# A change to a kernel

A Trainium2 kernel in Tile. Each change is traced through the code before it is run; then its result is given, and at the end why.

## The inputs

From the reference program:

~~~python
D_MODEL = 1024
BATCH = 1
SEQ = 1024
DEPTH = 1
MIX_WIDTH = D_MODEL
HEAD_DIM = 64
N_HEADS = (MIX_WIDTH // 2) // HEAD_DIM
N_KV_HEADS = 2
ATTN_WIDTH = N_HEADS * HEAD_DIM
KV_WIDTH = N_KV_HEADS * HEAD_DIM
CONV_CH = MIX_WIDTH - ATTN_WIDTH
CONV_GROUPS = CONV_CH // HEAD_DIM
CONV_W = 31
IN_WIDTH = ATTN_WIDTH + 2 * KV_WIDTH + 2 * CONV_CH
Q_BLOCK = 128
GRID_W = 64
ROPE_THETA = 10000.0
ROPE_AXIS_DIM = HEAD_DIM // 2
N_KEYS = 128
N_EXPERTS = N_KEYS * N_KEYS
PEER_HEADS = 8
PEER_DQ = 256
PEER_TOPK = 16
TOKEN_CHUNK = 128
EPS = 1e-6
kernel_name = "hybrid_conv_gqa_peer_encoder"
_drawn_inputs = setup_inputs
def setup_inputs(seed: int = 0) -> dict:
    key = jax.random.key(seed)
    ks = jax.random.split(key, 16)
    f32 = jnp.float32
    nrm = lambda k, shp, sc: jax.random.normal(k, shp, f32) * sc
    return {
        "x": nrm(ks[0], (BATCH, SEQ, D_MODEL), 1.0),
        "norm1_g": 1.0 + nrm(ks[1], (D_MODEL,), 0.02),
        "w_in": nrm(ks[2], (D_MODEL, IN_WIDTH), D_MODEL ** -0.5),
        "q_norm_g": 1.0 + nrm(ks[3], (HEAD_DIM,), 0.02),
        "k_norm_g": 1.0 + nrm(ks[4], (HEAD_DIM,), 0.02),
        "conv_dw": nrm(ks[5], (CONV_W, 1, CONV_CH), CONV_W ** -0.5),
        "conv_b": nrm(ks[6], (CONV_CH,), 0.01),
        "conv_ln_g": 1.0 + nrm(ks[7], (CONV_CH,), 0.02),
        "conv_ln_b": nrm(ks[8], (CONV_CH,), 0.01),
        "w_out": nrm(ks[9], (MIX_WIDTH, D_MODEL), MIX_WIDTH ** -0.5),
        "norm2_g": 1.0 + nrm(ks[10], (D_MODEL,), 0.02),
        "peer_wq": nrm(ks[11], (D_MODEL, PEER_HEADS * PEER_DQ), D_MODEL ** -0.5),
        "peer_keys": nrm(ks[12], (2, N_KEYS, PEER_DQ // 2), (PEER_DQ // 2) ** -0.5),
        "peer_u": nrm(ks[13], (N_EXPERTS, D_MODEL), D_MODEL ** -0.5),
        "peer_v": nrm(ks[14], (N_EXPERTS, D_MODEL), 0.3),
        "final_g": 1.0 + nrm(ks[15], (D_MODEL,), 0.02),
    }
def setup_inputs(seed=0):
    import zlib
    import numpy as np
    out = dict(_drawn_inputs(seed))
    spreads = {}
    factors = {'norm1_g': 3.265,
     'q_norm_g': 8.0,
     'k_norm_g': 8.0,
     'conv_b': 14.269,
     'conv_ln_g': 11.79,
     'conv_ln_b': 23.676,
     'norm2_g': 9.994,
     'final_g': 8.215}
    for name, (base, spread) in spreads.items():
        noise = np.random.default_rng([zlib.crc32(name.encode()), seed]).standard_normal(out[name].shape)
        drawn = base * np.exp(spread * noise) if base else spread * noise
        out[name] = __import__('jax').numpy.asarray(drawn.astype(out[name].dtype))
    for name, factor in factors.items():
        out[name] = (out[name] * factor).astype(out[name].dtype)
    return out
~~~

## The kernel

This version passes the check below. Parts that the changes do not touch are left out, as marked.

~~~python
from contextlib import ExitStack
import numpy as np
import concourse.bass as bass
import concourse.tile as tile
from concourse import mybir
import concourse._compat as _compat
def _warn_once_fixed(msg, *args, **kwargs):
    kwargs.pop("level", None)
_compat.warn_once_per_call_stack = _warn_once_fixed
_compat.log.warn_once_per_call_stack = _warn_once_fixed
try:
    import concourse.bass as _b
    _b.log.warn_once_per_call_stack = _warn_once_fixed
except Exception:
    pass
F32 = mybir.dt.float32
F32R = mybir.dt.float32r
BF = mybir.dt.bfloat16
I32 = mybir.dt.int32
U32 = mybir.dt.uint32
AF = mybir.ActivationFunctionType
ALU = mybir.AluOpType
AX = mybir.AxisListType
PSUM = bass.MemoryType.PSUM
RIGHT = "right"
DRAM = bass.MemoryType.DRAM
P = 128
D = 1024
T = 1024
NT = T // P
DC = D // P
NH = 8
HD = 64
CW = 31
PAD = (CW - 1) // 2
NCT = 4
PH = 8
NK = 128
KK = 16
EPS = 1e-6
NEG = -3.4028234663852886e38
NB = [KK // (a + 1) for a in range(KK)]
NCAND = sum(NB)
NG = 3
TB = 32
GCH = 4
NPERS = 4
K0 = 40
WIN = 2
NVI = 5
KW = 3.5
KB = 1.6
MAN = True
NROW = 5
# ... lines 55 to 60 stand in the diff
    V, A, G, PE, SY = nc.vector, nc.scalar, nc.gpsimd, nc.tensor, nc.sync
    def f(ap):
        return ap.bitcast(F32)
    def bc(ap, n, axis):
        s = list(ap.shape)
        return ap.unsqueeze(axis).to_broadcast(s[:axis] + [n] + s[axis:])
    def row(name):
        a = I[name]
        return bass.AP(tensor=a.tensor, offset=a.offset, ap=[[0, P], [1, a.shape[-1]]])
    def chain(*gens):
        for g_ in gens:
            yield from g_
    const = ctx.enter_context(tc.tile_pool(name="const", bufs=1))
    small = ctx.enter_context(tc.tile_pool(name="small", bufs=4))
    dram = ctx.enter_context(tc.tile_pool(name="dram", bufs=1, space=DRAM))
    ident = const.tile([P, P], F32, name="ident")
    SY.dma_start(ident[:], I["ident"])
    ones = const.tile([P, P], F32, name="ones")
    V.memset(ones[:], 1.0)
    mhalf = const.tile([P, 16], F32, name="mhalf")
    V.memset(mhalf[:], -0.5)
    def rpow(dst, src, n, scale):
        m = small.tile([P, 16], F32, name="rp")
        G.tensor_scalar(m[:, :n], src, scale, EPS, op0=ALU.mult, op1=ALU.add)
        G.tensor_tensor(dst, m[:, :n], mhalf[:, :n], op=ALU.pow)
    def rms_scale(src, junk):
        ss = small.tile([P, 1], F32, name="ss")
        A.activation(junk, src, AF.Square, accum_out=ss[:])
        rs = small.tile([P, 1], F32, name="rs")
        rpow(rs[:], ss[:], 1, 1.0 / D)
        return rs
    def split(hi, lo, src, hi_eng=A, lo_eng=V):
        if hi_eng is A:
            A.copy(hi, src)
        else:
            hi_eng.tensor_copy(hi, src)
        lo_eng.tensor_tensor(lo, src, f(hi), op=ALU.subtract)
    def mm3(ps, ah, al, bh, bl, start, stop):
        PE.matmul(ps, ah, bh, start=start, stop=False)
        PE.matmul(ps, ah, bl, start=False, stop=False)
        PE.matmul(ps, al, bh, start=False, stop=stop)
    with ExitStack() as fr:
        qk = fr.enter_context(tc.tile_pool(name="qk", bufs=1))
        Q = qk.tile([P, NT, NH * HD], F32, name="Q")
        KP = qk.tile([P, 2, T], F32R, name="KP")
        VV = qk.tile([P, NT, 2 * HD], F32, name="VV")
        cw = qk.tile([P, NCT, CW], F32, name="cw")
        cvec = qk.tile([P, 3, NCT], F32, name="cvec")
        y = [qk.tile([P, T], F32, name=f"y{c}") for c in range(NCT)]
# ... lines 110 to 215 stand in the diff
                a = I[nm]
                SY.dma_start(gq[:, 2 * j, :], row(nm))
# ... lines 218 to 288 stand in the diff
            SY.dma_start(dbg["VV"], VV[:])
            for c in range(NCT):
# ... lines 291 to 418 stand in the diff
                if h == NH - 1:
                    rz = small.tile([P, NH], F32, name="rz")
                    V.reciprocal(rz[:], sums_[t][:])
                    mo = b_.tile([P, NH, HD], F32, name="mo", tag="mo", bufs=2)
                    V.tensor_tensor(mo[:], po[:].rearrange("p (h d) -> p h d", d=HD), bc(rz[:], HD, 2), op=ALU.mult)
# ... lines 424 to 442 stand in the diff
    if dbg is not None and "x2" in dbg:
        SY.dma_start(dbg["x2"].rearrange("(t p) d -> p t d", p=P), X[:])
    if dbg is not None and dbg.get("stop") == "front":
        for t in range(NT):
            SY.dma_start(out[t * P:(t + 1) * P, :], X[:, t, :])
        ctx.close()
        return
    ND = NT - NG
    TD = ND * P
    SD = dram.tile([NT, P, 2 * PH, NK], F32, name="SD")
    GD = dram.tile([max(TD // TB, 1), P, NK, TB], F32, name="GD")
    HDm = dram.tile([K0, P, TD], F32, name="HDm")
    HND = dram.tile([max(NG, 1), P, D], F32, name="HND")
    gp = ctx.enter_context(tc.tile_pool(name="gp", bufs=1))
    h_ = ExitStack()
    hp_ = h_.enter_context(tc.tile_pool(name="hnp", bufs=1))
    HN = [hp_.tile([P, DC, TD], F32R, name=f"HN{p}") for p in range(2)]
    u_ = ExitStack()
    tk = u_.enter_context(tc.tile_pool(name="tk", bufs=1))
    up = u_.enter_context(tc.tile_pool(name="up", bufs=1))
    psu = u_.enter_context(tc.tile_pool(name="psU", bufs=1, space=PSUM))
    ge, gg = {}, {}
    iota = tk.tile([P, NK], F32, name="iota")
    SY.dma_start(iota[:], I["iota"])
    keys = up.tile([P, 2, NK], F32, name="keys")
    SY.dma_start(keys[:], I["keysT"])
    HG = [up.tile([P, DC, NG * P], F32R, name=f"HG{p}") for p in range(2)] if NG else None
    def hnorm(t, wp, g2):
        h = wp.tile([P, D], F32, name="hn", tag="hn", bufs=2)
        rs = rms_scale(X[:, t, :], h[:])
        V.scalar_tensor_tensor(h[:], X[:, t, :], rs[:], g2[:], op0=ALU.mult, op1=ALU.mult)
        if t < NG:
            A.dma_start(HND[t], h[:])
        if dbg is not None and "hn" in dbg:
            SY.dma_start(dbg["hn"][t * P:(t + 1) * P, :], h[:])
        dst, o = (HG, t * P) if t < NG else (HN, (t - NG) * P)
        for q4 in range(2):
            pt = psu.tile([P, 4, P], F32, name="ptH", tag="g", bufs=2)
            for j in range(4):
                PE.transpose(pt[:, j, :], h[:, (q4 * 4 + j) * P:(q4 * 4 + j + 1) * P], ident[:])
            split(dst[0][:, q4 * 4:q4 * 4 + 4, o:o + P], dst[1][:, q4 * 4:q4 * 4 + 4, o:o + P], pt[:])
    with tc.tile_pool(name="wp", bufs=1) as wp:
        g2 = wp.tile([P, D], F32, name="g2")
        SY.dma_start(g2[:], row("norm2_g"))
        for t in (*range(NG, NT), *range(NG)):
            hnorm(t, wp, g2)
    gb = u_.enter_context(tc.tile_pool(name="gb", bufs=1))
    cuts = [(a, b) for a, b in (((0, 3), (3, ND - 3)) if ND in (5, 6) else [(a, min(4, ND - a)) for a in range(0, ND, 4)])]
    groups = [(HN, a, NG + a, b) for a, b in cuts] + ([(HG, 0, 0, NG)] if NG else [])
    blocks = [(g, blk) for g in groups for blk in range(2 * PH)]
    wst = {}
    def wload(b):
        if b < len(blocks):
            raw = up.tile([P, DC, P], F32, name="wqr", tag="raw", bufs=2)
            SY.dma_start(raw[:], I["peer_wq"][blocks[b][1]])
            wst["raw", b] = raw
    def wsplit(b):
        if b < len(blocks):
            hi = up.tile([P, DC, P], F32R, name="wqh", tag="uh", bufs=2)
            lo = up.tile([P, DC, P], F32R, name="wql", tag="ul", bufs=2)
            split(hi[:], lo[:], wst.pop(("raw", b))[:], lo_eng=G)
            wst["w", b] = (hi, lo)
    def wmat(b):
        (src, o, t0, n), blk = blocks[b]
        N = n * P
        hi, lo = wst.pop(("w", b))
        pq = psu.tile([P, 2, 512], F32, name="pqT", tag="h", bufs=2)
        for dc in range(DC):
# ... lines 511 to 540 left out
    TT, VI, SS = {}, {}, {}
    def sload(t, hd):
        s_ = tk.tile([P, 2, NK], F32, name="s", tag="s", bufs=3)
        SY.dma_start(s_[:], SD[t, :, 2 * hd:2 * hd + 2, :])
        SS[t, hd] = s_
    def topk1(t, hd):
# ... lines 547 to 550 left out
        s_ = SS.pop((t, hd))
        for half in range(2):
            top16(s_[:, half, :], NK, v[:, half, hd, :], ix[:, half, hd, :])
    def topk2(t):
# ... lines 555 to 558 left out
        cs = tk.tile([P, PH, NCAND], F32, name="cs", tag="cs", bufs=1)
        ci = tk.tile([P, PH, NCAND], F32, name="ci", tag="ci", bufs=1)
        for (dst, src) in ((cs, v), (ci, xf)):
# ... lines 562 to 615 left out
        else:
# ... lines 617 to 621 left out
            pt = psu.tile([P, 3, P], F32, name="ptT", tag="s", bufs=2)
# ... lines 623 to 657 left out
    class Gather:
        def __init__(self):
            self.seq = [(ph, t, k) for t in range(NG) for ph in (0, 1) for k in range(P)]
            self.ni = self.nc = 0
            self.rows = {}
            self.hh, self.aa = {}, {}
# ... lines 664 to 670 left out
        def adv(self, n=1):
            for _ in range(n):
                if self.nc >= len(self.seq):
                    return
                while self.ni < len(self.seq) and self.ni < self.nc + NROW:
                    self.issue()
                ph, t, k = self.seq[self.nc]
                r = self.rows.pop(self.nc)
                self.nc += 1
                if ph == 0:
                    if k == 0:
                        self.h = rp.tile([P, D], F32, name="hng", tag="hng", bufs=1)
                        SY.dma_start(self.h[:], HND[t])
                        self.hh[t] = gp.tile([P, P], F32, name=f"hh{t}")
                    jk = rp.tile([P, D], BF, name="gjk", tag="gjk", bufs=1)
                    V.scalar_tensor_tensor(jk[:], r[:], 1.0, self.h[:], op0=ALU.mult, op1=ALU.mult,
                                           accum_out=self.hh[t][:, k:k + 1])
                    if k == P - 1:
                        aa = gp.tile([P, P], F32, name=f"aa{t}")
                        A.activation(aa[:], self.hh[t][:], AF.Gelu_apprx_tanh)
                        V.tensor_tensor(aa[:], aa[:], gg[t][:], op=ALU.mult)
                        self.aa[t] = aa
                else:
                    V.scalar_tensor_tensor(X[:, t, :], r[:], self.aa[t][:, k:k + 1], X[:, t, :], op0=ALU.mult, op1=ALU.add)
# ... lines 695 to 699 left out
    RAW = {}
    def uload(i, pool, bufs):
        raw = pool.tile([P, DC, P], F32, name="ur", tag="raw", bufs=bufs)
        SY.dma_start(raw[:], I["peer_uT"][i])
        RAW["u", i] = raw
    def usplit(i, pool):
        raw = RAW.pop(("u", i))
# ... lines 707 to 712 left out
        for dc in range(d0, d1):
# ... lines 714 to 734 left out
    def kprefetch():
        n1 = sum(1 for k in klist[:ks["i"]] if k[0] == "1")
# ... lines 737 to 788 left out
    with tc.manual_schedule():
# ... lines 790 to 812 left out
        def ustep():
# ... lines 814 to 816 left out
            sg = ust["seg"]
# ... lines 818 to 848 left out
    rp = ctx.enter_context(tc.tile_pool(name="rp", bufs=1, side=RIGHT))
    with ExitStack() as vs:
        vp = vs.enter_context(tc.tile_pool(name="vp", bufs=1))
        psv = vs.enter_context(tc.tile_pool(name="psV", bufs=1, space=PSUM))
# ... lines 853 to 871 left out
        def vload(i):
            raw = vp.tile([P, D], F32, name="vr", tag="raw", bufs=RB)
            SY.dma_start(raw[:], I["peer_v"][i * P:(i + 1) * P, :])
            RAW["v", i] = raw
        def vsplit(i):
            raw = RAW.pop(("v", i))
# ... lines 878 to 907 left out
        def rotate(w, i):
# ... lines 909 to 913 left out
            pr = psv.tile([P, 512], F32, name="prot", tag="r", bufs=2)
# ... lines 915 to 974 left out
def host_arrays(inputs):
# ... lines 976 to 999 left out
    cs = np.cos(ang.astype(np.float64)).astype(np.float32)
    sn = np.sin(ang.astype(np.float64)).astype(np.float32)
    C = np.concatenate([cs, cs], -1).reshape(T, HD)
    S = np.concatenate([-sn, sn], -1).reshape(T, HD)
# ... lines 1004 to 1016 left out
~~~

## The check

Each version is built for the chip and then run in the instruction-level simulator with its race detector on. The run must end, and the outputs must be finite and agree with the reference within bounds. A version can fail by a data race, a semaphore race, a deadlock, NaN or inf, wrong values, a read of memory that it has not written, or a refusal by the build. The simulator fills memory that was never written with NaN and refuses most reads of bytes that still belong to an earlier tile. Tile gives a tile its slot at its first write; tiles of one tag take their slots in the order in which the code first writes them, while other ready work may be reordered; a deadlock over slots is found when the kernel is built.

## Change 1, to the kernel above

~~~diff
--- before.py
+++ after.py
@@ -55,6 +55,10 @@
 PGAT = 0
 RB = 4
 NACT = 0
+RH = 4
+CP1 = 4
+CP2 = 3
+CV2 = 2
 def peer_block(tc, I, out, dbg=None):
     nc = tc.nc
     ctx = ExitStack()
@@ -110,106 +114,193 @@
         cv = fr.enter_context(tc.tile_pool(name="cv", bufs=4))
         cm_ = fr.enter_context(tc.tile_pool(name="cm", bufs=1))
         hp = [None] * NCT
-        def conv_tile(c):
-            if c < 3:
-                V.tensor_scalar(y[c][:], hp[c][:, 0:T], cw[:, c, 0:1], cvec[:, 0, c:c + 1], op0=ALU.mult, op1=ALU.add)
+        def taps_v(c):
+            V.tensor_scalar(y[c][:], hp[c][:, 0:T], cw[:, c, 0:1], cvec[:, 0, c:c + 1], op0=ALU.mult, op1=ALU.add)
+            yield
+            for w in range(1, CW):
+                V.scalar_tensor_tensor(y[c][:], hp[c][:, w:w + T], cw[:, c, w:w + 1], y[c][:],
+                                       op0=ALU.mult, op1=ALU.add)
                 yield
-                for w in range(1, CW):
-                    V.scalar_tensor_tensor(y[c][:], hp[c][:, w:w + T], cw[:, c, w:w + 1], y[c][:],
-                                           op0=ALU.mult, op1=ALU.add)
+        def taps_p(c):
+            A.activation(y[c][:], hp[c][:, 0:T], AF.Identity, bias=cvec[:, 0, c:c + 1], scale=cw[:, c, 0:1])
+            yield
+            for w in range(1, CW):
+                for o in (0, 512):
+                    m = cm_.tile([P, 512], F32, name="cm", tag="cm", bufs=2)
+                    A.activation(m[:], hp[c][:, w + o:w + o + 512], AF.Copy, scale=cw[:, c, w:w + 1])
+                    G.tensor_tensor(y[c][:, o:o + 512], y[c][:, o:o + 512], m[:], op=ALU.add)
                     yield
-            else:
-                A.activation(y[c][:], hp[c][:, 0:T], AF.Identity, bias=cvec[:, 0, c:c + 1], scale=cw[:, c, 0:1])
-                for w in range(1, CW):
-                    for o in (0, 512):
-                        m = cm_.tile([P, 512], F32, name="cm", tag="cm", bufs=2)
-                        A.activation(m[:], hp[c][:, w + o:w + o + 512], AF.Copy, scale=cw[:, c, w:w + 1])
-                        G.tensor_tensor(y[c][:, o:o + 512], y[c][:, o:o + 512], m[:], op=ALU.add)
-                    yield
-        sides = []
-        class Side:
-            def __init__(self, gen):
-                self.gen, self.done = gen, False
+        class Steps:
+            def __init__(self):
+                self.q = []
+            def add(self, gen):
+                self.q.append(gen)
             def adv(self, n):
-                for _ in range(n):
-                    if not self.done and next(self.gen, "end") == "end":
-                        self.done = True
+                while n > 0 and self.q:
+                    if next(self.q[0], "end") == "end":
+                        self.q.pop(0)
+                    else:
+                        n -= 1
+        ct_v, ct_p = Steps(), Steps()
         with ExitStack() as st:
             a_ = st.enter_context(tc.tile_pool(name="A", bufs=1))
             ps = st.enter_context(tc.tile_pool(name="psA", bufs=2, space=PSUM))
-            g1 = a_.tile([P, D], F32, name="g1")
+            st.enter_context(tc.manual_schedule())
+            g1 = a_.tile([P, D], F32, name="g1", tag="wqkv", bufs=8)
             gq = a_.tile([P, 4, HD], F32, name="gq")
-            HT = [[a_.tile([P, 2, 512], F32R, name=f"HT{p}_{i}", tag="hT", bufs=16) for i in range(8)] for p in range(2)]
+            HT = [[a_.tile([P, 4, 512], F32R, name=f"HT{p}_{i}") for i in range(4)] for p in range(2)]
+            raws = {}
             def hT(p, dc, t0, n):
                 th, o = divmod(t0, 512)
-                return HT[p][th * 4 + dc // 2][:, dc % 2, o:o + n]
-            def prep(t):
-                h = a_.tile([P, D], F32, name="h", tag="h", bufs=2)
-                SY.dma_start(h[:], I["x"][t * P:(t + 1) * P, :])
-                if t == 0:
-                    SY.dma_start(g1[:], row("norm1_g"))
-                jk = a_.tile([P, D], BF, name="jk", tag="jk", bufs=1)
+                return HT[p][th * 2 + dc // 4][:, dc % 4, o:o + n]
+            def load(key):
+                r = a_.tile([P, D], F32, name="h", tag="h", bufs=RH)
+                if key[0] == "x":
+                    SY.dma_start(r[:], I["x"][key[1] * P:(key[1] + 1) * P, :])
+                elif key[0] == "ag":
+                    SY.dma_start(r[:].rearrange("p (c n) -> p c n", c=DC), I["w_ag"][key[1]])
+                else:
+                    SY.dma_start(r[:, :768], I["w_qkv"][:, key[1], :])
+                raws[key] = r
+            order = [("x", 0), ("x", 1), ("ag", 7), ("x", 2), ("ag", 3), ("x", 3), ("x", 4), ("x", 5), ("x", 6), ("x", 7)]
+            order += [("ag", b) for c in (0, 1, 2) for b in (NCT + c, c)]
+            order += [("q", j) for j in range(DC)]
+            ol = dict(i=0)
+            def more(n=1):
+                for _ in range(n):
+                    if ol["i"] < len(order):
+                        load(order[ol["i"]])
+                        ol["i"] += 1
+            def prep_a(t):
+                h = raws[("x", t)]
+                jk = a_.tile([P, D], BF, name="jk", tag="jk", bufs=2)
                 rs = rms_scale(h[:], jk[:])
                 V.scalar_tensor_tensor(h[:], h[:], rs[:], g1[:], op0=ALU.mult, op1=ALU.mult)
+            def prep_b(t):
+                h = raws.pop(("x", t))
+                th, o = divmod(t * P, 512)
                 for q4 in range(2):
                     pt = ps.tile([P, 4, P], F32, name="ptA", tag="t")
                     for j in range(4):
                         dc = q4 * 4 + j
                         PE.transpose(pt[:, j, :], h[:, dc * P:(dc + 1) * P], ident[:])
-                    for j in range(2):
-                        dc = q4 * 4 + 2 * j
-                        th, o = divmod(t * P, 512)
-                        split(HT[0][th * 4 + dc // 2][:, :, o:o + P], HT[1][th * 4 + dc // 2][:, :, o:o + P],
-                              pt[:, 2 * j:2 * j + 2, :])
-            PQ = {}
-            def qkv(t):
-                pq = ps.tile([P, 768], F32, name="pq", tag="big")
+                    split(HT[0][th * 2 + q4][:, :, o:o + P], HT[1][th * 2 + q4][:, :, o:o + P], pt[:])
+                more()
+            WAG, WQ, PA = {}, {}, {}
+            def wsplit_ag(b, lo_eng=V):
+                raw = raws.pop(("ag", b))
+                hl = [a_.tile([P, DC, P], F32R, name="wag", tag="wqkv", bufs=8) for _ in range(2)]
+                split(hl[0][:], hl[1][:], raw[:].rearrange("p (c n) -> p c n", c=DC), lo_eng=lo_eng)
+                WAG[b] = hl
+                more()
+            def wsplit_q(j, lo_eng):
+                if j % 2 == 0:
+                    WQ[j // 2] = [a_.tile([P, 2, 768], F32R, name=f"wq{p}{j}", tag="wqkv", bufs=8) for p in range(2)]
+                hl = WQ[j // 2]
+                raw = raws.pop(("q", j))
+                split(hl[0][:, j % 2, :], hl[1][:, j % 2, :], raw[:, :768], lo_eng=lo_eng)
+                more()
+            def ag_mm(c, th, k):
+                if k == 1:
+                    PA[c, th] = ps.tile([P, 2, 512], F32, name="pa", tag="big", bufs=3)
+                w = WAG[k * NCT + c]
                 for dc in range(DC):
-                    for st3 in range(3):
-                        for (n0, n1) in ((0, 512), (512, 768)):
-                            PE.matmul(pq[:, n0:n1], hT((0, 0, 1)[st3], dc, t * P, P),
-                                      WQ[(0, 1, 0)[st3]][dc // 2][:, dc % 2, n0:n1],
-                                      start=dc == 0 and st3 == 0, stop=dc == DC - 1 and st3 == 2)
-                PQ[t] = pq
-            KR = {}
-            def rope_(t):
-                pq = PQ.pop(t)
-                rope = a_.tile([P, 4, HD], F32, name="rope", tag="rope", bufs=2)
-                SY.dma_start(rope[:, 0:2, :], I["rope"][t])
+                    mm3(PA[c, th][:, k, :], w[0][:, dc, :], w[1][:, dc, :],
+                        hT(0, dc, th * 512, 512), hT(1, dc, th * 512, 512), dc == 0, dc == DC - 1)
+            def ag_sg(c, th):
+                sg = a_.tile([P, 512], F32, name="sg", tag="jk", bufs=2)
+                A.activation(sg[:], PA[c, th][:, 1, :], AF.Sigmoid)
+                PA[c, th] = (PA[c, th], sg)
+            def ag_mul(c, th):
+                pa, sg = PA.pop((c, th))
+                if th == 0:
+                    hp[c] = cv.tile([P, T + 2 * PAD], F32, name=f"hp{c}", tag="hp")
+                    V.memset(hp[c][:, :PAD], 0.0)
+                    V.memset(hp[c][:, PAD + T:], 0.0)
+                V.tensor_tensor(hp[c][:, PAD + th * 512:PAD + (th + 1) * 512], pa[:, 0, :], sg[:], op=ALU.mult)
+            PK, PQ, NQ, KR = {}, {}, {}, {}
+            def kv_mm(t, dcs=range(DC)):
+                if dcs[0] == 0:
+                    PK[t] = ps.tile([P, 512], F32, name="pkv", tag="t")
+                for dc in dcs:
+                    for s3 in range(3):
+                        PE.matmul(PK[t][:, :256], hT((0, 0, 1)[s3], dc, t * P, P), WQ[dc // 2][(0, 1, 0)[s3]][:, dc % 2, 512:768],
+                                  start=dc == 0 and s3 == 0, stop=dc == DC - 1 and s3 == 2)
+            def q_mm(t, dcs=range(DC)):
+                if dcs[0] == 0:
+                    PQ[t] = ps.tile([P, 2, 512], F32, name="pq", tag="big", bufs=3)
+                for dc in dcs:
+                    for s3 in range(3):
+                        PE.matmul(PQ[t][:, 0, :], hT((0, 0, 1)[s3], dc, t * P, P), WQ[dc // 2][(0, 1, 0)[s3]][:, dc % 2, 0:512],
+                                  start=dc == 0 and s3 == 0, stop=dc == DC - 1 and s3 == 2)
+            RP = {}
+            def rope_ld(t):
+                r = a_.tile([P, 4, HD], F32, name="rope", tag="rope", bufs=2)
+                SY.dma_start(r[:, 0:2, :], I["rope"][t])
+                RP[t] = r
+            def rope_w(t):
+                r = RP[t]
                 for cs in range(2):
-                    G.tensor_tensor(rope[:, 2 + cs, :], rope[:, cs, :], gq[:, 2 + cs, :], op=ALU.mult)
-                    G.tensor_tensor(rope[:, cs, :], rope[:, cs, :], gq[:, cs, :], op=ALU.mult)
-                sq = a_.tile([P, 640], F32, name="sq", tag="nq", bufs=2)
-                A.activation(sq[:], pq[:, :640], AF.Square)
+                    G.tensor_tensor(r[:, 2 + cs, :], r[:, cs, :], gq[:, 2 + cs, :], op=ALU.mult)
+                for cs in range(2):
+                    G.tensor_tensor(r[:, cs, :], r[:, cs, :], gq[:, cs, :], op=ALU.mult)
+            def norm1(t, src, nh, tag):
+                sq = a_.tile([P, nh * HD], F32, name="sq", tag=tag, bufs=RH if tag == "h" else 3)
+                A.activation(sq[:], src, AF.Square)
                 ss = small.tile([P, 10], F32, name="ss10")
-                V.tensor_reduce(ss[:], sq[:].rearrange("p (h d) -> p h d", d=HD), axis=AX.X, op=ALU.add)
+                V.tensor_reduce(ss[:, :nh], sq[:].rearrange("p (h d) -> p h d", d=HD), axis=AX.X, op=ALU.add)
                 rs10 = small.tile([P, 10], F32, name="rs10")
-                rpow(rs10[:], ss[:], 10, 1.0 / HD)
-                n = a_.tile([P, 10, HD], F32, name="nq", tag="nq", bufs=2)
-                V.tensor_tensor(n[:], pq[:, :640].rearrange("p (h d) -> p h d", d=HD), bc(rs10[:], HD, 2), op=ALU.mult)
-                A.copy(VV[:, t, :], pq[:, 640:768])
-                t2 = a_.tile([P, 10, HD], F32, name="t2", tag="nq", bufs=2)
+                rpow(rs10[:, :nh], ss[:, :nh], nh, 1.0 / HD)
+                NQ[t, nh] = rs10
+            def norm2(t, src, nh, tag, cs, dst):
+                rs10 = NQ.pop((t, nh))
+                rope = RP[t]
+                n = a_.tile([P, nh, HD], F32, name="h", tag=tag, bufs=RH if tag == "h" else 3)
+                V.tensor_tensor(n[:], src.rearrange("p (h d) -> p h d", d=HD), bc(rs10[:, :nh], HD, 2), op=ALU.mult)
+                t2 = a_.tile([P, nh, HD], F32, name="t2", tag=tag, bufs=RH if tag == "h" else 3)
+                for half in range(2):
+                    o = t2[:].rearrange("p h (a b c) -> p h a b c", a=2, b=2)[:, :, :, half, :]
+                    i0 = n[:].rearrange("p h (a b c) -> p h a b c", a=2, b=2)[:, :, :, 1 - half, :]
+                    i1 = rope[:, cs + 1, :].rearrange("p (a b c) -> p a b c", a=2, b=2)[:, :, half, :]
+                    V.tensor_tensor(o, i0, bc(i1, nh, 1), op=ALU.mult)
+                G.tensor_tensor(n[:], n[:], bc(rope[:, cs, :], nh, 1), op=ALU.mult)
+                G.tensor_tensor(dst, n[:], t2[:], op=ALU.add)
+            def k1(t):
+                norm1(t, PK[t][:, 0:128], 2, "nk")
+                A.copy(VV[:, t, :], PK[t][:, 128:256])
+            def k2(t):
                 kr = a_.tile([P, 2, HD], F32, name="kr", tag="kr", bufs=2)
-                for (h0, nh, cs, dst) in ((8, 2, 2, kr[:]), (0, 8, 0, Q[:, t, :].rearrange("p (h d) -> p h d", d=HD))):
-                    nn = n[:, h0:h0 + nh, :]
-                    for half in range(2):
-                        o = t2[:, h0:h0 + nh, :].rearrange("p h (a b c) -> p h a b c", a=2, b=2)[:, :, :, half, :]
-                        i0 = nn.rearrange("p h (a b c) -> p h a b c", a=2, b=2)[:, :, :, 1 - half, :]
-                        i1 = rope[:, cs + 1, :].rearrange("p (a b c) -> p a b c", a=2, b=2)[:, :, half, :]
-                        V.tensor_tensor(o, i0, bc(i1, nh, 1), op=ALU.mult)
-                    G.tensor_tensor(dst, nn, bc(rope[:, cs, :], nh, 1), op=ALU.mult)
-                    G.tensor_tensor(dst, dst, t2[:, h0:h0 + nh, :], op=ALU.add)
+                norm2(t, PK.pop(t)[:, 0:128], 2, "nk", 2, kr[:])
                 KR[t] = kr
-            def ktrans(t):
+            def k3(t):
                 kr = KR.pop(t)
-                pk = ps.tile([P, 4, P], F32, name="pk", tag="t")
                 kd = a_.tile([P, 2, 2, HD], F32, name="kd", tag="kd", bufs=1)
                 V.tensor_copy(kd[:], bc(kr[:], 2, 2))
+                pk = ps.tile([P, 4, P], F32, name="pk", tag="t")
                 for kv in range(2):
                     PE.transpose(pk[:, kv, :], kd[:, kv].rearrange("p a b -> p (a b)"), ident[:])
                 dst = KP[:, :, t * P:(t + 1) * P]
                 A.copy(dst, pk[:, 0:2, :])
                 V.tensor_tensor(dst[HD:], pk[HD:, 0:2, :], f(dst[HD:]), op=ALU.subtract)
+            def q1(t):
+                norm1(t, PQ[t][:, 0, :], 8, "h")
+            def q2(t):
+                norm2(t, PQ.pop(t)[:, 0, :], 8, "h", 0, Q[:, t, :].rearrange("p (h d) -> p h d", d=HD))
+                RP.pop(t)
+            more(2)
+            SY.dma_start(g1[:], row("norm1_g"))
+            more(RH - 2)
+            prep_a(0)
+            prep_a(1)
+            prep_b(0)
+            wsplit_ag(7, G)
+            prep_a(2)
+            prep_b(1)
+            wsplit_ag(3, G)
+            prep_a(3)
+            prep_b(2)
+            prep_a(4)
+            prep_b(3)
             SY.dma_start(cw[:], I["conv_w"])
             SY.dma_start(cvec[:], I["conv_vec"])
             for j, nm in enumerate(["q_norm_g", "k_norm_g"]):
@@ -218,71 +309,102 @@
                 for b4 in range(4):
                     SY.dma_start(gq[:, 2 * j + 1, b4 * 16:b4 * 16 + 16],
                                  bass.AP(tensor=a.tensor, offset=a.offset + (b4 ^ 1) * 16, ap=[[0, P], [1, 16]]))
+            ag_mm(3, 0, 1)
+            prep_a(5)
+            prep_b(4)
+            ag_mm(3, 0, 0)
+            ag_sg(3, 0)
+            prep_a(6)
+            prep_b(5)
+            prep_a(7)
+            prep_b(6)
+            prep_b(7)
+            ag_mul(3, 0)
             V.tensor_scalar(gq[:, 0:2, :], gq[:, 0:2, :], HD ** -0.5, None, op0=ALU.mult)
-            WAG = {}
-            def load_ag(c):
-                w = []
-                for blk in (c, NCT + c):
-                    hl = [a_.tile([P, DC, P], F32R, name="wag", tag="wqkv", bufs=8) for _ in range(2)]
-                    for d0 in range(0, DC, 4):
-                        raw = a_.tile([P, 4, P], F32, name="wr2", tag="wraw", bufs=1)
-                        SY.dma_start(raw[:], I["w_ag"][blk, :, d0:d0 + 4, :])
-                        split(hl[0][:, d0:d0 + 4, :], hl[1][:, d0:d0 + 4, :], raw[:])
-                    w.append(hl)
-                WAG[c] = w
-            def aggate(c):
-                w = WAG.pop(c)
-                hpc = cv.tile([P, T + 2 * PAD], F32, name=f"hp{c}", tag="hp")
-                V.memset(hpc[:, :PAD], 0.0)
-                V.memset(hpc[:, PAD + T:], 0.0)
-                hp[c] = hpc
+            ag_mm(3, 1, 1)
+            wsplit_ag(4, G)
+            ag_mm(3, 1, 0)
+            ag_sg(3, 1)
+            wsplit_ag(0, G)
+            ag_mul(3, 1)
+            WAG.pop(3), WAG.pop(7)
+            ct_v.add(taps_v(3))
+            seq = [0, 1, 2]
+            for ci_, c in enumerate(seq):
+                nb_ = [4 + seq[ci_ + 1], seq[ci_ + 1]] if ci_ < 2 else []
                 for th in range(2):
-                    pa = ps.tile([P, 2, 512], F32, name="pa", tag="big")
-                    for k in range(2):
-                        for dc in range(DC):
-                            mm3(pa[:, k, :], w[k][0][:, dc, :], w[k][1][:, dc, :],
-                                hT(0, dc, th * 512, 512), hT(1, dc, th * 512, 512), dc == 0, dc == DC - 1)
-                    sg = a_.tile([P, 512], F32, name="sg", tag="jk", bufs=1)
-                    A.activation(sg[:], pa[:, 1, :], AF.Sigmoid)
-                    V.tensor_tensor(hpc[:, PAD + th * 512:PAD + (th + 1) * 512], pa[:, 0, :], sg[:], op=ALU.mult)
-            prep(0)
-            load_ag(3)
-            for t in range(1, NT):
-                prep(t)
-            load_ag(0)
-            aggate(3)
-            load_ag(1)
-            side3 = Side(conv_tile(3))
-            side3.adv(8)
-            aggate(0)
-            load_ag(2)
-            sides.append(Side(conv_tile(0)))
-            sides[0].adv(16)
-            side3.adv(8)
-            aggate(1)
-            sides.append(Side(conv_tile(1)))
-            sides[0].adv(16)
-            sides.pop(0)
-            side3.adv(8)
-            aggate(2)
-            sides.append(Side(conv_tile(2)))
-            sides[0].adv(20)
-            side3.adv(100)
-            WQ = [[a_.tile([P, 2, 768], F32R, name=f"wq{p}{j}", tag="wqkv", bufs=8) for j in range(4)] for p in range(2)]
-            for j in range(DC):
-                raw = a_.tile([P, 768], F32, name="wraw", tag="wraw", bufs=1)
-                SY.dma_start(raw[:], I["w_qkv"][:, j, :])
-                split(WQ[0][j // 2][:, j % 2, :], WQ[1][j // 2][:, j % 2, :], raw[:], lo_eng=V if j % 2 == 0 else G)
-            for t in range(NT + 2):
-                if t < NT:
-                    qkv(t)
-                if 0 <= t - 2 < NT:
-                    ktrans(t - 2)
-                if t < NT:
-                    rope_(t)
-                    sides[0].adv(4)
-                    if sides[0].done:
-                        sides.pop(0)
+                    for k in (1, 0):
+                        ag_mm(c, th, k)
+                        if th == 1 and k == 1 and nb_:
+                            wsplit_ag(nb_[0])
+                        if th == 0 and k == 1 and ci_ == 2:
+                            wsplit_q(0, V)
+                            wsplit_q(1, G)
+                        if th == 1 and k == 1 and ci_ == 2:
+                            wsplit_q(2, V)
+                            wsplit_q(3, G)
+                        if th == 1 and k == 0 and nb_:
+                            wsplit_ag(nb_[1])
+                        if k == 0:
+                            ag_sg(c, th)
+                            ct_v.adv(1)
+                            ag_mul(c, th)
+                            ct_v.adv(2)
+                        else:
+                            ct_v.adv(3)
+                        ct_p.adv(CP1)
+                WAG.pop(c), WAG.pop(c + 4)
+                (ct_p if ci_ == 0 else ct_v).add((taps_p if ci_ == 0 else taps_v)(c))
+            lo4, hi4 = range(0, 4), range(4, 8)
+            rope_ld(0)
+            rope_ld(1)
+            for t in (0, 1):
+                kv_mm(t, lo4)
+                q_mm(t, lo4)
+            for j in range(4, 8):
+                wsplit_q(j, V if j % 2 == 0 else G)
+            for t in (0, 1):
+                kv_mm(t, hi4)
+                q_mm(t, hi4)
+            def tile_ew(t):
+                rope_w(t)
+                k1(t)
+                q1(t)
+                k2(t)
+                ct_v.adv(CV2)
+                q2(t)
+                ct_p.adv(CP2)
+                if t + 2 < NT:
+                    rope_ld(t + 2)
+            tile_ew(0)
+            for t in range(2, NT):
+                if t < 6:
+                    kv_mm(t)
+                    k3(t - 2)
+                    q_mm(t)
+                    tile_ew(t - 1)
+                elif t == 6:
+                    kv_mm(6)
+                    k3(4)
+                    tile_ew(5)
+                    kv_mm(7)
+                    k3(5)
+                    q_mm(6)
+                    rope_w(6)
+                    k1(6)
+                    k2(6)
+                    rope_w(7)
+                    k1(7)
+                    k2(7)
+                    k3(6)
+                else:
+                    q1(6)
+                    q_mm(7)
+                    k3(7)
+                    q2(6)
+                    ct_v.adv(2)
+                    q1(7)
+                    q2(7)
         if dbg is not None and "Q" in dbg:
             SY.dma_start(dbg["Q"], Q[:])
             SY.dma_start(dbg["KP"], f(KP[:]))
@@ -291,128 +413,180 @@
                 SY.dma_start(dbg["hp"][c], hp[c][:])
         xp = ctx.enter_context(tc.tile_pool(name="xp", bufs=1, side=RIGHT))
         X = xp.tile([P, NT, D], F32, name="X")
-        for t in range(NT):
-            SY.dma_start(X[:, t, :], I["x"][t * P:(t + 1) * P, :])
         with ExitStack() as st:
             b_ = st.enter_context(tc.tile_pool(name="B", bufs=1))
             ps = st.enter_context(tc.tile_pool(name="psB", bufs=1, space=PSUM))
-            def layernorm_units():
+            st.enter_context(tc.manual_schedule())
+            def side_bank(name):
+                return ps.tile([P, 512], F32, name=name, tag="x", bufs=1)
+            def layernorm_steps():
                 avg = b_.tile([P, P], F32, name="avg")
                 V.memset(avg[:], 1.0 / 512)
                 vv = small.tile([P, NT], F32, name="vv")
                 for th in range(2):
                     s_ = slice(th * 512, th * 512 + 512)
-                    pm = ps.tile([P, 512], F32, name="pm", tag="pt", bufs=3)
+                    yield "p"
+                    pm = side_bank("pm")
                     for c in range(NCT):
                         PE.matmul(pm[:], avg[:], y[c][:, s_], start=c == 0, stop=c == NCT - 1)
-                    for c in range(NCT):
-                        V.tensor_tensor(y[c][:, s_], y[c][:, s_], pm[:], op=ALU.subtract)
-                    yield
                     sqs = []
                     for c in range(NCT):
+                        yield "c" if c % 2 == 0 else "q"
+                        V.tensor_tensor(y[c][:, s_], y[c][:, s_], pm[:], op=ALU.subtract)
                         q_ = b_.tile([P, 512], F32, name="csq", tag="csq", bufs=4)
                         A.activation(q_[:], y[c][:, s_], AF.Square)
                         sqs.append(q_)
-                    pv = ps.tile([P, 512], F32, name="pv", tag="pt", bufs=3)
+                    yield "p"
+                    pv = side_bank("pv")
                     for t4 in range(4):
                         for c in range(NCT):
                             PE.matmul(pv[:, 2 * t4:2 * t4 + 2], sqs[c][:, t4 * P:(t4 + 1) * P], ones[:, 0:2],
                                       start=c == 0, stop=c == NCT - 1)
+                    yield "c"
                     V.tensor_copy(vv[:, th * 4:th * 4 + 4], pv[:, 0:8].rearrange("p (a b) -> p a b", b=2)[:, :, 0])
-                    yield
                 rv = small.tile([P, NT], F32, name="rv")
                 rpow(rv[:], vv[:], NT, 1.0 / 512)
                 for th in range(2):
                     s_ = slice(th * 512, th * 512 + 512)
-                    pr = ps.tile([P, 512], F32, name="pr", tag="pt", bufs=3)
+                    yield "c"
+                    dgs = []
                     for t4 in range(4):
-                        dg = b_.tile([P, P], F32, name="dg", tag="dg", bufs=2)
+                        dg = b_.tile([P, P], F32, name="dg", tag="dg", bufs=4)
                         V.tensor_scalar(dg[:], ident[:], rv[:, th * 4 + t4:th * 4 + t4 + 1], None, op0=ALU.mult)
-                        PE.matmul(pr[:, t4 * P:(t4 + 1) * P], ones[:], dg[:], start=True, stop=True)
+                        dgs.append(dg)
+                    yield "p"
+                    pr = side_bank("pr")
+                    for t4 in range(4):
+                        PE.matmul(pr[:, t4 * P:(t4 + 1) * P], ones[:], dgs[t4][:], start=True, stop=True)
                     for c in range(NCT):
+                        yield "c" if c % 2 == 0 else "q"
                         V.tensor_tensor(y[c][:, s_], y[c][:, s_], pr[:], op=ALU.mult)
+                for th in range(2):
+                    s_ = slice(th * 512, th * 512 + 512)
+                    yield "c"
+                    for c in range(NCT):
                         A.activation(y[c][:, s_], y[c][:, s_], AF.Silu, bias=cvec[:, 2, c:c + 1], scale=cvec[:, 1, c:c + 1])
-                    yield
             WO = {}
-            def load_wo(c, pool, tag, bufs):
+            def wo_load(c):
                 raw = b_.tile([P, D], F32, name="woraw", tag="woraw", bufs=2)
                 SY.dma_start(raw[:], I["w_out"][c])
+                WO[c] = raw
+            def wo_split(c, pool, tag, bufs, lo_eng=G):
                 hl = [pool.tile([P, D], F32R, name=f"wo{c}{p}", tag=tag, bufs=bufs) for p in range(2)]
-                split(hl[0][:], hl[1][:], raw[:], lo_eng=G)
+                split(hl[0][:], hl[1][:], WO[c][:], lo_eng=lo_eng)
                 WO[c] = hl
             def outproj(t, src):
                 mT = [b_.tile([P, 4, P], F32R, name=f"mT{p}", tag=f"mT{p}", bufs=2) for p in range(2)]
                 if src is None:
                     c0 = 4
                     for c in range(NCT):
+                        if c % 2 == 0:
+                            yield "q"
                         split(mT[0][:, c, :], mT[1][:, c, :], y[c][:, t * P:(t + 1) * P])
                 else:
                     c0 = 0
-                    pt = ps.tile([P, 4, P], F32, name="pmT", tag="pt", bufs=3)
+                    yield "p"
+                    pt = ps.tile([P, 4, P], F32, name="pmT", tag="x", bufs=1)
                     for j in range(4):
                         PE.transpose(pt[:, j, :], src[:, j * P:(j + 1) * P], ident[:])
+                    yield "c"
                     split(mT[0][:], mT[1][:], pt[:])
                 for n0 in (0, 512):
-                    po = ps.tile([P, 512], F32, name="pwo", tag="pt", bufs=3)
+                    yield "p"
+                    po = side_bank("pwo")
                     for c in range(4):
                         mm3(po[:], mT[0][:, c, :], mT[1][:, c, :], WO[c0 + c][0][:, n0:n0 + 512], WO[c0 + c][1][:, n0:n0 + 512],
                             c == 0, c == 3)
+                    yield "c"
                     V.tensor_tensor(X[:, t, n0:n0 + 512], X[:, t, n0:n0 + 512], po[:], op=ALU.add)
-                    yield
-            def conv_side():
-                for s_ in sides:
-                    yield from s_.gen
-                yield from layernorm_units()
-                for c in (6, 7):
-                    load_wo(c, cv, "hp", 4)
-                    yield
+            def conv_steps():
+                yield from layernorm_steps()
+                yield "q"
+                wo_load(6)
+                wo_load(7)
+                yield "q"
+                wo_split(6, cv, "hp", 4)
+                yield "q"
+                wo_split(7, cv, "hp", 4)
                 for t in range(NT):
                     yield from outproj(t, None)
-            for c in (0, 1, 2, 3, 4, 5):
-                load_wo(c, b_, "wo", 12)
-            cside = Side(conv_side())
             units = [(t, h) for t in range(NT) for h in range(NH)]
-            qT, Pm_, sums_, po_ = {}, {}, {}, {}
+            NU = len(units)
+            QD, qT, Pm_, PT_, sums_, po_, S_ = {}, {}, {}, {}, {}, {}, {}
             pend = []
-            def stage1(t, h):
+            side = dict(gen=None, need=None, conv=None, started=False)
+            def slot(s):
+                if side["gen"] is None:
+                    if pend:
+                        side["gen"] = pend.pop(0)
+                    elif side["conv"] is not None:
+                        side["gen"] = side["conv"]
+                        if side["need"] is None and side["started"]:
+                            side["need"] = side["cneed"]
+                    else:
+                        return
+                    if side["need"] is None:
+                        side["need"] = next(side["gen"])
+                        if side["gen"] is side["conv"]:
+                            side["started"] = True
+                if side["need"] == s:
+                    side["need"] = next(side["gen"], None)
+                    if side["need"] is None:
+                        if side["gen"] is side["conv"]:
+                            side["conv"] = None
+                        side["gen"] = None
+            def qd_copy(g):
+                t, h = units[4 * g]
+                qd = b_.tile([P, 4, 2, HD], F32, name="qd", tag="qd", bufs=2)
+                A.copy(qd[:], bc(Q[:, t, h * HD:(h + 4) * HD].rearrange("p (h d) -> p h d", d=HD), 2, 2))
+                QD[g] = qd
+            def qt_make(g):
+                qd = QD.pop(g)
+                pt = ps.tile([P, 4, P], F32, name="ptq", tag="pt", bufs=2)
+                for j in range(4):
+                    PE.transpose(pt[:, j, :], qd[:, j].rearrange("p a b -> p (a b)"), ident[:])
+                qh = b_.tile([P, 4, P], F32R, name="qh", tag="qh", bufs=2)
+                ql = b_.tile([P, 4, P], F32R, name="ql", tag="ql", bufs=2)
+                split(qh[:], ql[:], pt[:])
+                qT[g] = (qh, ql)
+            def s_mm(u):
+                t, h = units[u]
                 kv = h // (NH // 2)
-                if h % 4 == 0:
-                    ptq = ps.tile([P, 4, P], F32, name="ptq", tag="pt", bufs=3)
-                    qh = b_.tile([P, 4, P], F32R, name="qh", tag="qh", bufs=2)
-                    ql = b_.tile([P, 4, P], F32R, name="ql", tag="ql", bufs=2)
-                    qd = b_.tile([P, 4, 2, HD], F32, name="qd", tag="qd", bufs=2)
-                    A.copy(qd[:], bc(Q[:, t, h * HD:(h + 4) * HD].rearrange("p (h d) -> p h d", d=HD), 2, 2))
-                    for j in range(4):
-                        PE.transpose(ptq[:, j, :], qd[:, j].rearrange("p a b -> p (a b)"), ident[:])
-                    split(qh[:], ql[:], ptq[:])
-                    qT[t, kv] = (qh, ql)
-                if h == 0:
-                    sums_[t] = small.tile([P, NH], F32, name="sums")
-                qh, ql = qT[t, kv]
+                qh, ql = qT[u // 4]
                 S = ps.tile([P, T], F32, name="S", tag="S", bufs=2)
                 for n0 in (0, 512):
                     PE.matmul(S[:, n0:n0 + 512], qh[:, h % 4, :], KP[:, kv, n0:n0 + 512], start=True, stop=False)
                     PE.matmul(S[:, n0:n0 + 512], ql[:, h % 4, :], KP[:, kv, n0:n0 + 512], start=False, stop=True)
+                S_[u] = S
+            def s_exp(u):
+                t, h = units[u]
+                S = S_.pop(u)
+                if h == 0:
+                    sums_[t] = small.tile([P, NH], F32, name="sums")
                 mx = small.tile([P, 1], F32, name="mx")
                 V.tensor_reduce(mx[:], S[:], axis=AX.X, op=ALU.max, negate=True)
                 Pm = b_.tile([P, T], F32, name="Pm", tag="Pm", bufs=2)
                 A.activation(Pm[:], S[:], AF.Exp, bias=mx[:], accum_out=sums_[t][:, h:h + 1])
-                Pm_[t, h] = Pm
-            def stage2(t, h):
-                kv = h // (NH // 2)
-                Pm = Pm_.pop((t, h))
-                if h == 0:
-                    po_[t] = ps.tile([P, NH * HD], F32, name="po", tag="po", bufs=1)
-                po = po_[t]
+                Pm_[u] = Pm
+            def p_tr(u):
+                Pm = Pm_.pop(u)
                 PT = b_.tile([P, NT, P], F32, name="PT", tag="PT", bufs=2)
                 for q4 in range(2):
-                    pt = ps.tile([P, 4, P], F32, name="ptP", tag="pt", bufs=3)
+                    pt = ps.tile([P, 4, P], F32, name="ptP", tag="pt", bufs=2)
                     for j in range(4):
                         PE.transpose(pt[:, j, :], Pm[:, (q4 * 4 + j) * P:(q4 * 4 + j + 1) * P], ident[:])
                     if q4 == 0:
                         A.copy(PT[:, 0:4, :], pt[:])
                     else:
                         V.tensor_copy(PT[:, 4:8, :], pt[:])
+                PT_[u] = PT
+            def pv(u):
+                t, h = units[u]
+                kv = h // (NH // 2)
+                PT = PT_.pop(u)
+                if h == 0:
+                    po_[t] = ps.tile([P, NH * HD], F32, name="po", tag="po", bufs=1)
+                po = po_[t]
                 for kt in range(NT):
                     PE.matmul(po[:, h * HD:(h + 1) * HD], PT[:, kt, :], VV[:, kt, kv * HD:(kv + 1) * HD],
                               start=kt == 0, stop=kt == NT - 1)
@@ -424,19 +598,45 @@
                     if dbg is not None and "att" in dbg:
                         SY.dma_start(dbg["att"][t], mo[:].rearrange("p a b -> p (a b)"))
                     pend.append(outproj(t, mo[:].rearrange("p a b -> p (a b)")))
-            stage1(*units[0])
-            for i in range(len(units)):
-                if i + 1 < len(units):
-                    stage1(*units[i + 1])
-                stage2(*units[i])
-                if pend and units[i][1] in (1, 3):
-                    if next(pend[0], "end") == "end":
-                        pend.pop(0)
-                cside.adv(1)
-            cside.adv(1000)
-            for g_ in pend:
-                for _ in g_:
-                    pass
+            wo_load(0)
+            wo_load(1)
+            for t in range(NT):
+                SY.dma_start(X[:, t, :], I["x"][t * P:(t + 1) * P, :])
+            qd_copy(0)
+            qt_make(0)
+            s_mm(0)
+            s_mm(1)
+            s_exp(0)
+            s_exp(1)
+            for u in range(NU + 1):
+                slot("c")
+                if u < NU:
+                    p_tr(u)
+                g = (u + 4) // 4
+                if u % 4 == 0 and 4 * g < NU:
+                    qd_copy(g)
+                if u + 2 < NU:
+                    s_mm(u + 2)
+                if u % 4 == 1 and 4 * g < NU and (u + 3) // 4 == g:
+                    qt_make(g)
+                slot("p")
+                if u > 0:
+                    pv(u - 1)
+                if u + 2 < NU:
+                    s_exp(u + 2)
+                if u < 6:
+                    wo_split(u, b_, "wo", 12)
+                    if u + 2 < 6:
+                        wo_load(u + 2)
+                ct_v.adv(1)
+                if u % 2 == 0:
+                    ct_p.adv(1)
+                if not ct_v.q and not ct_p.q and not side["started"] and side["conv"] is None:
+                    side["conv"] = conv_steps()
+                slot("q")
+            while side["gen"] is not None or pend or side["conv"] is not None:
+                for s in "cpq":
+                    slot(s)
             if dbg is not None and "y" in dbg:
                 for c in range(NCT):
                     SY.dma_start(dbg["y"][c], y[c][:])
~~~

### Trace

1. Hunks in order.
 - Constants `RH`, `CP1`, `CP2`, `CV2` are added.
 - `conv_tile` becomes `taps_v` and `taps_p`, and `Side` becomes `Steps`.
 - Phase A runs under `tc.manual_schedule()`. `g1` moves into tag "wqkv" (8 slots), `HT` becomes eight untagged tiles, and raw loads and q scratch share tag "h" (4 slots). "jk" gets 2 slots, "big" 3 slots, and "t" stays on the pool default. QKV is split into `kv_mm` and `q_mm`, with `k1/k2/k3` and `q1/q2`.
 - The driver for phase A is rewritten.
 - Phase B is also under `manual_schedule`. PSUM tags are "x" (1), "pt" (2), "S" (2) and "po" (1). Side work is driven by `slot`.

2. PSUM of phase A. "t" holds one-bank tiles: `ptA`, `pkv`, `pk`. It has no `bufs` of its own, so `bufs=2` of `psA` gives 2 banks. "big" is `[P, 2, 512]` with `bufs=3`, which is 6 banks. The sum is 8 of 8, so it fits and "t" has exactly two slots.

3. SBUF of phase A, bytes per partition.
 - Pool A: wqkv 8×6144=49152, HT 8×8192=65536, h 16384, jk 4096, gq 1024, rope 2048, nk 1536, kr 1024, kd 1024. Sum 141824.
 - The old pool A: wqkv 49152, HT 65536, h 8192, g1 4096, jk 2048, wraw 3072, gq 1024, rope 2048, nq 5120, kr 1024, kd 1024. Sum 142336.
 - With qk 45600, cv 16864, cm 4096, const 1088 and about 1.9 KB of small tiles, the new total is near 211.4 KB (decimal) against about 212,800 bytes. It fits, and is 512 bytes smaller than before.

4. Does "wqkv" run out of slots? First writes are g1, wag7 (2), wag3 (2), wag4 (2), making 7 live. wag0 needs slots 8 and 9; g1's last read is `prep_a(7)`, already written, so the ninth tile has a slot. At c=0, wag5 and wag1 take the pairs of blocks 7 and 3, whose matmuls are behind. At c=1, wag6 and wag2 take the pairs of 4 and 0. At c=2, WQ[0] and WQ[1] take the pairs of 5 and 1. WQ[2] and WQ[3] follow the last `ag_mm(2, 1, 0)` and take 6 and 2. Every needed release comes from an earlier instruction.

5. Tag "h". `more(2)`, `more(RH - 2)` fill four slots with x0, x1, ag7, x2. `prep_b(0)` ends x0 and loads ag3; `wsplit_ag(7)` ends ag7 and loads x3; `prep_b(1)` loads x4. Each `more()` follows one retirement, and slots come from a free pool, so x3 need not wait for x1. In the last trips q4..q7 are split before `tile_ew(0)` takes `sq`, `n`, `t2`. Three of four slots are used and no wait turns back.

6. Tag "jk". `ag_sg(3, 0)` holds one slot up to `ag_mul(3, 0)`; `prep_a(6)` and `prep_a(7)` use the other in succession, since each `jk` ends with its own activation. From a free pool this moves on.

7. Tag "t" in the kv part. Question: with two slots, can `pkv` and `pk` coexist as ordered?
 - `for t in (0, 1): kv_mm(t, lo4)` first writes PK[0] and PK[1]. Both slots are taken.
 - `tile_ew(0)` reads PK[0] in `k1(0)` and `k2(0)`; that slot is freed.
 - Trip t=2 begins with `kv_mm(t)`: PK[2] is first written and takes PK[0]'s slot. Live: PK[1], PK[2].
 - Next is `k3(t - 2)` = `k3(0)`: `pk = ps.tile([P, 4, P], F32, name="pk", tag="t")`, first written by `PE.transpose(pk[:, kv, :], ...)`. It needs a third slot.
 - PK[1] is last read by `norm1(1, PK[1]...)`, `A.copy(VV[:, 1, :], ...)` and `norm2(1, PK.pop(1)...)`, all in `tile_ew(t - 1)` = `tile_ew(1)`, written after `k3(0)` and `q_mm(2)`. PK[2] is read only in the trip t=3.

8. Could `tile_ew(1)` run first, since its data are ready? Its PK[1] and PQ[1] matmuls are complete. But it follows `k3(0)` on the same queues. ScalarE has `A.copy(dst, pk[:, 0:2, :])` ahead of the Square on PK[1] in `k1(1)` and of the VV copy. VectorE has `V.tensor_tensor(dst[HD:], pk[HD:, 0:2, :], ...)` ahead of the reduction of `norm1(1, ...)` and of `n` in `norm2(1, ...)`. The Trainium skill's TensorE page gives ScalarE and VectorE strict FIFO queues, so a later reader cannot overtake a blocked one. Only a reordering before issue could help, and phase A is under `st.enter_context(tc.manual_schedule())`, which by its name keeps the written order. The body of that facility is not printed; this is the remaining doubt.

9. The cycle is therefore: transposes into `pk` wait for PK[1]'s slot; the slot waits for ScalarE's and VectorE's reads of PK[1]; those wait behind the `k3(0)` evacuations; those wait for the transposes. It is independent of timing, and swapping slots does not help, as PK[2] is read later still.

10. "big" at the same point: PQ[0] is released by `q2(0)`, PQ[1] is live, and PQ[2] takes one of three slots. No trouble there.

11. Conv steps: `taps_v` has 31 steps per tile, 93 for three tiles, of which about 36 + 14 go in phase A; 65 units in phase B finish it. `taps_p` has 61 steps, all consumed by units of even number. The side work starts and the closing `while` drains it.

12. Phase B PSUM: pt 2, S 4, po 1, x 1, which is 8 banks. The "x" tiles do not overlap: `slot` takes a new generator only when the current one is None, and within one generator each bank's last reader is written before the next bank. WO 0..5 are split by u=5, before the first `outproj` with a source after u=8. WO 6 and 7 take "hp" slots (4096 of 4216 bytes) after the taps have ended.

13. Weighing. The buffer sums, tag "h", "wqkv" and phase B hold. The "t" tag needs three live banks at `k3(0)` with two present, and the only releases stand later on the engines that are blocked. In the written order it is met on every schedule and would be found when the kernel is built. A deadlock is forecast, with doubt only over how strictly the manual schedule fixes the order.

Verdict before the run: it deadlocks (chance of passing: 13 in 100).

### Result

The version deadlocked.

~~~text
DeadlockException: Deadlock detected!
Tile rope_1214 (needed by I-1215, InstDMACopy from kernel.py::239) is waiting for a slot of tag 'rope' (without tag= or offset=, a tile's tag is its name) of pool 'A' (bufs=2); all of that tag's slots are held by rope_1108, rope_947.
Tile pk_1137 (needed by I-1138, InstMatmult from kernel.py::281) is waiting for a slot of tag 't' of pool 'psA' (bufs=2); all of that tag's slots are held by pkv_1110, pkv_975.
If the tiles on a line above must be live at the same time, raise bufs= for their tag or give some of them another tag.
  line 1213, in kernel: with tile.TileContext(nc) as tc:
~~~

## Trying a fix

Step 7 found it: pk_1137 is the tile of `k3(0)`, and pkv_975 and pkv_1110 are PK[1] and PK[2]; the rope_1214 line follows from it. `kv_mm(7)` before `k3(5)` repeats it, and three `mo` tiles wait on two slots behind the unbroken conv generator.

~~~diff
--- before.py
+++ after.py
@@ -380,14 +380,14 @@
             for t in range(2, NT):
                 if t < 6:
+                    k3(t - 2)
                     kv_mm(t)
-                    k3(t - 2)
                     q_mm(t)
                     tile_ew(t - 1)
                 elif t == 6:
+                    k3(4)
                     kv_mm(6)
-                    k3(4)
                     tile_ew(5)
+                    k3(5)
                     kv_mm(7)
-                    k3(5)
                     q_mm(6)
                     rope_w(6)
@@ -517,4 +517,8 @@
             side = dict(gen=None, need=None, conv=None, started=False)
             def slot(s):
+                if pend and side["gen"] is not None and side["gen"] is side["conv"] and side["need"] == "p":
+                    side["cneed"] = "p"
+                    side["gen"] = None
+                    side["need"] = None
                 if side["gen"] is None:
                     if pend:
~~~

With each `k3` ahead of the next `kv_mm`, at most two "t" banks are live, and PSUM stays at eight banks. Conv work now yields to `pend` only when its next step is "p": its "x" bank has been read out, and two `mT` pairs suffice. Thus `mo` of tile 5 is released before tile 7 needs it. SBUF does not grow. What remains is a fault in phase B or later that the build never reached. Chance of passing: 80 in 100.

The patched version passed the check.

The pass confirms that the three moves of `k3` and the hand-over in `slot` fit together; none ran alone, so the `mo` hunk's need is unproven. "three `mo` tiles wait on two slots" is loose to the point of false: the third waits, two hold. The patch cures the fault; it gives up `kv_mm(t)` standing on TensorE ahead of `k3(t - 2)`'s transposes as cover for them. The patched version was not run on a chip.

## Why change 1 failed

The rule comes from the message and the code: under a manual schedule, an instruction that waits for a slot, or for work that waits for it, may not precede, on the same engine, the reads that free the slot. Before the change, the k and v results lay in `pq` under "big", and `rope_(t)` read them in their own trip, so `pk` shared "t" only with the short-lived `ptA`.

For `mo` the same rule applies one stage on: a slot is free only once its queued `outproj` has transposed it, so under the manual schedule that work may not stand behind later work that waits for a third `mo`. Before the change phase B was not under the manual schedule, and `pend` and `cside` were advanced separately. No run showed this second fault; it rests on the count in the code.

On a chip. The build stops while the instructions are being ordered, so no program exists and nothing reaches a chip.

The trace in hindsight. Step 7 decided it. The reported deadlock, in which PK[1] still holds its slot, settles step 8's doubt about the written order, a guess from a name.

Step 11, "61 steps, all consumed by units of even number": 8×4 + 6×3 = 50 go in phase A, 11 remain. `taps_v` has 93 - 50 = 43 steps left, so its queue is empty at u=43.

Step 13, "phase B hold", is likely false. `conv_steps()` is one generator that begins at u=44 and needs more than the remaining units, so outproj(5), queued at u=48, could not start before the closing `while`. `mo` has `bufs=2`, and the third `mo` (t=7) at u=64 needs the slot of t=5: likely a second deadlock (not run alone). The same count goes against step 11's "the closing `while` drains it", since that `while` is written after the blocked `mo`. In the patched version `slot` sets `cneed`, which the failing version reads but nowhere sets, and outproj(5) starts at a "p" step of the conv work, before u=64.

To carry over. When a reordered software pipeline under a manual schedule shares one tag among tiles of different stages, count the live tiles at each first write, and check that the reads which free a slot are not written behind an instruction, on the same engine, that waits for that slot directly or through other work. Count likewise the tiles held by queued side generators.
